# A change to a kernel

A Trainium2 kernel in Tile. Each change is traced through the code before it is run; then its result is given, and at the end why.

## The inputs

From the reference program:

~~~python
D_MODEL = 1024
BATCH = 1
SEQ = 1024
DEPTH = 2
N_A_LAYERS = DEPTH // 2
N_B_LAYERS = DEPTH - N_A_LAYERS
SSM_WIDTH = D_MODEL
GROUP = 16
N_GROUPS = SSM_WIDTH // GROUP
STATE = 64
DT_MIN = 1e-3
DT_MAX = 1e-1
N_HEADS = 16
HEAD_DIM = D_MODEL // N_HEADS
ATTN_WIDTH = N_HEADS * HEAD_DIM
Q_BLOCK = 128
EPS = 1e-6
kernel_name = "yoco_s5_fox_adaln_hybrid"
_drawn_inputs = setup_inputs
def setup_inputs(seed: int = 0) -> dict:
    key = jax.random.key(seed)
    ks = iter(jax.random.split(key, 40))
    f32 = jnp.float32
    def nrm(shape, scale):
        return scale * jax.random.normal(next(ks), shape, f32)
    D, E, G, P, NA, NB = D_MODEL, SSM_WIDTH, N_GROUPS, STATE, N_A_LAYERS, N_B_LAYERS
    AW, H = ATTN_WIDTH, N_HEADS
    inp = {}
    inp['x'] = nrm((BATCH, SEQ, D), 1.0)
    inp['c'] = nrm((BATCH, D), 1.0)
    inp['a_norm_g'] = 1.0 + nrm((NA, D), 0.02)
    inp['a_mod_w'] = nrm((NA, D, 3 * D), 0.5 * D ** -0.5)
    inp['a_mod_b'] = nrm((NA, 3 * D), 0.02)
    inp['a_w_in'] = nrm((NA, D, 2 * E), D ** -0.5)
    inp['a_log_dt'] = jax.random.uniform(next(ks), (NA, G), f32, math.log(DT_MIN), math.log(DT_MAX))
    inp['a_A_re'] = -0.5 + nrm((NA, G, P), 0.01)
    inp['a_A_im'] = math.pi * jnp.broadcast_to(jnp.arange(P, dtype=f32), (NA, G, P)) + nrm((NA, G, P), 0.01)
    inp['a_B_re'] = nrm((NA, G, P, GROUP), (2 * GROUP) ** -0.5)
    inp['a_B_im'] = nrm((NA, G, P, GROUP), (2 * GROUP) ** -0.5)
    inp['a_C_re'] = nrm((NA, G, GROUP, P), 0.5)
    inp['a_C_im'] = nrm((NA, G, GROUP, P), 0.5)
    inp['a_D'] = nrm((NA, E), 1.0)
    inp['a_w_glu'] = nrm((NA, E, E), E ** -0.5)
    inp['a_b_glu'] = nrm((NA, E), 0.02)
    inp['a_w_out'] = nrm((NA, E, D), E ** -0.5)
    inp['kv_norm_g'] = 1.0 + nrm((D,), 0.02)
    inp['kv_mod_w'] = nrm((D, 2 * D), 0.5 * D ** -0.5)
    inp['kv_mod_b'] = nrm((2 * D,), 0.02)
    inp['kv_w'] = nrm((D, 2 * AW + H), D ** -0.5)
    inp['kv_f_bias'] = jax.random.uniform(next(ks), (H,), f32, 1.0, 4.0)
    inp['k_norm_g'] = 1.0 + nrm((HEAD_DIM,), 0.02)
    inp['b_norm_g'] = 1.0 + nrm((NB, D), 0.02)
    inp['b_mod_w'] = nrm((NB, D, 3 * D), 0.5 * D ** -0.5)
    inp['b_mod_b'] = nrm((NB, 3 * D), 0.02)
    inp['b_w_in'] = nrm((NB, D, 2 * AW), D ** -0.5)
    inp['q_norm_g'] = 1.0 + nrm((NB, HEAD_DIM), 0.02)
    inp['b_w_out'] = nrm((NB, AW, D), AW ** -0.5)
    return inp
def setup_inputs(seed=0):
    import zlib
    import numpy as np
    out = dict(_drawn_inputs(seed))
    spreads = {}
    factors = {'a_norm_g': 8.0,
     'a_mod_b': 7.971,
     'a_A_re': 8.0,
     'a_b_glu': 8.0,
     'kv_norm_g': 8.0,
     'kv_mod_b': 8.0,
     'k_norm_g': 8.0,
     'b_norm_g': 8.0,
     'b_mod_b': 7.332,
     'q_norm_g': 8.0}
    for name, (base, spread) in spreads.items():
        noise = np.random.default_rng([zlib.crc32(name.encode()), seed]).standard_normal(out[name].shape)
        drawn = base * np.exp(spread * noise) if base else spread * noise
        out[name] = jnp.asarray(drawn.astype(out[name].dtype))
    for name, factor in factors.items():
        out[name] = (out[name] * factor).astype(out[name].dtype)
    return out
~~~

## The kernel

This version passes the check below. Parts that the changes do not touch are left out, as marked.

~~~python
import itertools
import math
from contextlib import ExitStack
import numpy as np
import concourse.bass as bass
import concourse.tile as tile
from concourse import mybir
from concourse.bass_utils import run_bass_kernel_spmd
from concourse.masks import make_identity
F32 = mybir.dt.float32
F32R = mybir.dt.float32r
BF16 = mybir.dt.bfloat16
AF = mybir.ActivationFunctionType
ALU = mybir.AluOpType
PSUM = bass.MemoryType.PSUM
DRAM = bass.MemoryType.DRAM
P = 128
D = 1024
KT = D // P
L = 1024
NG = 64
GC = 16
NS = 64
TC = 8
NCH = L // TC
NH = 16
HD = 64
HL = L // 2
EPS = 1e-6
BIG = 1e30
# ... lines 31 to 37 stand in the diff
           (4, 0), (5, 0), (6, 0), (7, 0), (6, 1), (7, 1), (4, 1), (5, 1))
PI_LO = 3.1415925
def trunk(tc, a, out):
    nc = tc.nc
    V, S, G, T, Q = nc.vector, nc.scalar, nc.gpsimd, nc.tensor, nc.sync
    top = ExitStack()
    with top:
        cst = top.enter_context(tc.tile_pool(name="cst", bufs=1))
        wpool = top.enter_context(tc.tile_pool(name="wpool", bufs=2))
        apool = top.enter_context(tc.tile_pool(name="apool", bufs=1))
        dram = top.enter_context(tc.tile_pool(name="dram", bufs=1, space=DRAM))
        pj = top.enter_context(tc.tile_pool(name="pj", bufs=2, space=PSUM))
        modx = ExitStack()
        modp = modx.enter_context(tc.tile_pool(name="modp", bufs=2, side="right"))
        def ctile(shape, nm, dt=F32):
            return cst.tile(shape, dt, name=nm, tag=nm)
# ... lines 54 to 56 left out
        G.memset(onesm, 1.0 / D)
        eps_t = ctile([P, 1], "eps_t")
        G.memset(eps_t, EPS)
        one_t = ctile([P, 1], "one_t")
        G.memset(one_t, 1.0)
        vecs = ctile([P, 98], "vecs")
        c_b = modp.tile([P, D], F32, name="c_b", tag="c_b", bufs=1)
        Q.dma_start(out=c_b, in_=a["c"].broadcast_to([P, D]))
        Q.dma_start(out=vecs, in_=a["vecs"])
        vec, at0 = {}, 0
        for nm, w in (("a_g", 8), ("kv_g", 8), ("b_g", 8), ("b_glu", 8), ("kg", 1), ("qg", 1), ("modb", 64)):
# ... lines 68 to 73 stand in the diff
            hi = wpool.tile(shape, F32R, name="w_hi", tag="w_hi")
            lo = wpool.tile(shape, F32R, name="w_lo", tag="w_lo")
            split(raw, hi, lo, None, l_eng)
# ... lines 77 to 99 stand in the diff
            ps = [pj.tile([P, HL], F32, name=f"pj_{nm}{i}", tag="pj") for i in range(2)]
            for ks in (range(KT - 1), range(KT - 1, KT)):
                for i in range(2):
                    project_part(ps[i], w, act, i, ks)
            return ps
        S.activation(c_b, c_b, AF.Silu)
        mod = ctile([P, 64], "mod")
        def gemv(mw, n):
# ... lines 108 to 116 stand in the diff
                mod_held.append((n, mw))
                mod_next[0] += 1
        def mod_take(behind, keep=0):
            while len(mod_held) > keep:
                n, mw = mod_held.pop(0)
                with tc.issue_after(behind):
                    gemv(mw, n)
        def mod_bias(lo, hi, nm):
            t = ctile([P, hi - lo], nm)
            V.tensor_tensor(out=t, in0=mod[:, lo:hi], in1=vec["modb"][:, lo:hi], op=ALU.add)
            return t
        def mod_scale(lo, hi, g, nm):
            t = mod_bias(lo, hi, nm)
            V.scalar_tensor_tensor(out=t, in0=t, scalar=1.0, in1=g, op0=ALU.add, op1=ALU.mult)
            V.tensor_scalar(out=t, in0=t, scalar1=-0.5, scalar2=None, op0=ALU.mult)
            return t
        def neg2_rsqrt(v, r, ps, o):
            S.activation(v, ps, AF.Identity, bias=eps_t)
            S.activation(r, v, AF.Ln)
            S.activation(r, r, AF.Exp, scale=-0.5)
            V.tensor_tensor(out=v, in0=v, in1=r, op=ALU.mult)
            V.tensor_tensor(out=v, in0=v, in1=r, op=ALU.mult)
            V.scalar_tensor_tensor(out=o, in0=v, scalar=-3.0, in1=r, op0=ALU.add, op1=ALU.mult)
        def modulated(x, k, i, s, sh, act, pool=None, l_eng=None):
            sl = slice(HL * i, HL * i + HL)
            h = pool.tile([P, HL], F32, name="hmod", tag="hmod", bufs=2) if pool else x[k][:, sl]
            S.activation(act[0][k][i], x[k][:, sl], AF.Identity, scale=s[:, k:k + 1], bias=sh[:, k:k + 1])
            V.tensor_scalar(out=h, in0=x[k][:, sl], scalar1=s[:, k:k + 1], scalar2=sh[:, k:k + 1], op0=ALU.mult, op1=ALU.add)
            (l_eng or V).tensor_tensor(out=act[1][k][i], in0=h, in1=act[0][k][i].bitcast(F32), op=ALU.subtract)
# ... lines 146 to 148 left out
        def y_rows(e):
            return y_d[e].rearrange("(i c) (g k) -> (c g) i k", c=GC, k=NCH)
        l0 = ExitStack()
        with l0:
            s5 = l0.enter_context(tc.tile_pool(name="s5", bufs=1, reuse_waits="tile"))
            x0x = ExitStack()
            xp = x0x.enter_context(tc.tile_pool(name="xp", bufs=1, reuse_waits="tile"))
            pj0 = x0x.enter_context(tc.tile_pool(name="pj0", bufs=1, space=PSUM, reuse_waits="tile"))
            tmp = x0x.enter_context(tc.tile_pool(name="s5tmp", bufs=1, reuse_waits="tile"))
# ... lines 158 to 164 left out
            def tt(o, x, y, op, eng=V):
                return eng.tensor_tensor(out=o, in0=x, in1=y, op=op).ins
            def mul(o, x, y, eng=V):
                return tt(o, x, y, ALU.mult, eng)
            def halves(nm, top_v, bot_v):
                t = (tmp if nm[0] == "s" else s5).tile([P, 1], F32, name=nm, tag=nm)
                G.memset(t[0:64], top_v)
                G.memset(t[64:128], bot_v)
# ... lines 173 to 180 left out
            G.memset(ebase, e32)
            def exp_exact(o, y, t, base):
                G.tensor_tensor(out=o, in0=base, in1=y, op=ALU.pow)
                V.tensor_scalar(out=t, in0=y, scalar1=ecorr, scalar2=1.0, op0=ALU.mult, op1=ALU.add)
# ... lines 185 to 189 left out
            V.tensor_scalar(out=ddt, in0=ident[0:NG, 0:NG], scalar1=dt1, scalar2=None, op0=ALU.mult)
            onest = tmp.tile([NG, P], F32, name="onest")
            G.memset(onest, 1.0)
            dps = pj0.tile([P, NG], F32, name="dps", tag="dps")
            T.matmul(dps[:, 0:NG], onest, ddt, start=True, stop=True)
# ... lines 195 to 202 left out
            q2 = q2x = modp.tile([P, L], F32, name="q2x", tag="q2x", bufs=1)
# ... lines 204 to 206 left out
            s_a, sc1, ga = (ctile([P, 8], nm) for nm in ("s_a", "sc1", "ga"))
            V.tensor_scalar(out=sc1, in0=vec["modb"][:, 8:16], scalar1=1.0, scalar2=None, op0=ALU.add)
            V.tensor_scalar(out=ga, in0=vec["a_g"], scalar1=-0.5, scalar2=None, op0=ALU.mult)
            u01 = [[pj0.tile([P, HL], F32, name=f"u{e}_{c}", tag=f"u{e}_{c}") for c in range(2)] for e in range(2)]
# ... lines 211 to 216 left out
            TOK = (0, 512, 768)
# ... lines 218 to 227 left out
            mps = [pj.tile([P, HL], F32, name=f"msx{i}", tag="pj") for i in range(2)]
            for k in range(KT):
# ... lines 230 to 236 left out
                for i in range(2):
                    hi, xs = act[0][k][i][:, 0:HL], xt[:, HL * i:HL * i + HL]
# ... lines 239 to 249 left out
            raw2 = wpool.tile([P, KT, P], F32, name="w_raw", tag="w_raw", bufs=1)
# ... lines 251 to 253 left out
            for k in range(KT):
                last_mod = mod_tile(k)
                hi, b = act[0][k][1][:, HL:], vec["modb"][:, k:k + 1]
# ... lines 257 to 263 left out
            for i in range(2):
                sl = slice(HL * i, HL * i + HL)
                neg2_rsqrt(vx[:, sl], q2[:, sl], mps[i], q2[:, sl])
            def chunk(w, c, nm):
                ps = pj.tile([P, HL], F32, name=f"{nm}_{c}", tag="pj")
# ... lines 269 to 276 left out
            def u_strip(e, w=None, done=(), ets=()):
# ... lines 278 to 280 left out
                for c in (2, 0, 1):
# ... lines 282 to 289 left out
                    n, k0 = width(c), TOK[c] // TC
# ... lines 291 to 295 left out
            def z_strip(e):
                w = weight_strip(a["a_w_in"][8 + e], [P, KT, P], l_eng=V)
                ez = [s5.tile([P, TC, 64], F32, name=f"ez{i}", tag="et", bufs=3) for i in range(2)]
                for c in (2, 0, 1):
# ... lines 300 to 302 left out
                    n, i, k0 = width(c), TOK[c] // HL, TOK[c] % HL // TC
# ... lines 304 to 422 left out
            s5ps = l0.enter_context(tc.tile_pool(name="s5ps", bufs=1, space=PSUM, reuse_waits="tile"))
            sbm = l0.enter_context(tc.tile_pool(name="sbm", bufs=2, reuse_waits="tile"))
            sb = l0.enter_context(tc.tile_pool(name="sb", bufs=2, reuse_waits="tile"))
# ... lines 426 to 434 left out
            def tables(e, st):
# ... lines 436 to 441 left out
                end = tt(sT, sT, cT, ALU.subtract)
# ... lines 443 to 470 left out
            def turn_in(hb, st):
                ps = s5ps.tile([P, 4, P], F32, name="pin", tag="pin", bufs=1)
                for g in range(4):
                    end = T.transpose(out=ps[:, g, :], in_=st["wm"][:, g].rearrange("p c j -> p (c j)"), identity=ident).ins
# ... lines 475 to 487 left out
            def toeplitz(e, st):
                pk = st["pk"]
                kev = sbm.tile([GC, 8, 8, GC], F32, name="kev", tag="kev", bufs=1)
                for q in range(4):
                    S.activation(kev[:, q:8:4].rearrange("c h m d -> c h (m d)"), pk[32 * q:32 * q + GC], AF.Copy)
                mi = minb[e % 2]
                for j in range(8):
                    Q.dma_start(out=mi[j:P:8, :, j:8, :], in_=kev[:, :, 0:8 - j, :])
            def load_u(e, st):
                st["uu"] = sb.tile([P, 8, NCH], F32, name="uu", tag="uu")
                loaded.append(Q.dma_start(out=st["uu"], in_=u_d[P * e:P * e + P].rearrange("(g c) j k -> (c j) g k", c=GC)).ins)
            def states_in(e, st):
                v1, v2 = big("v1"), big("v2")
                st["v"] = v1, v2
                for hb in range(2):
                    vp_ = s5ps.tile([P, 4, P], F32, name="vps", tag="vps", bufs=2)
                    for g in range(4):
                        end = T.matmul(vp_[:, g, :], st["min"][:, 4 * hb + g, :], st["uu"][:, 4 * hb + g, :], start=True, stop=True).ins
                    S.activation(v1[:, 4 * hb:4 * hb + 4], vp_, AF.Copy)
                swap_halves(v2, v1)
                return end
            def scan(e, st):
                (v1, v2), (cT, sT) = st.pop("v"), st["tab"]
                n1 = NCH - 1
                S.activation(dT[:, :, 1:], dec[:, 8 * e:8 * e + 8].unsqueeze(2).broadcast_to([P, 8, n1]), AF.Copy)
                r1 = st["r1"] = big("r1")
                G.memset(r1[:, :, 0:1], 0.0)
                mul(r1[:, :, 1:], cT[:, :, 1:], v1[:, :, 0:n1])
                mul(v2[:, :, 0:n1], sT[:, :, 1:], v2[:, :, 0:n1])
                tt(r1[:, :, 1:], r1[:, :, 1:], v2[:, :, 0:n1], ALU.add)
                r2, r3 = st["r"] = big("v1"), big("v2")
                end = V.tensor_tensor_scan(out=r2.rearrange("p g k -> p (g k)"), data0=dT.rearrange("p g k -> p (g k)"),
                                           data1=r1.rearrange("p g k -> p (g k)"), initial=0.0, op0=ALU.mult, op1=ALU.add).ins
                swap_halves(r3, r2, Q)
                return end
            def rotate_back(st):
# ... lines 524 to 526 left out
                return tt(r1, r1, sT, ALU.subtract)
            def states_out(e, st):
                r1, moa, uu, mi = st["r1"], st["moa"], st["uu"], minb[e % 2]
                yb = big("r1")
                for hb in range(2):
                    py = s5ps.tile([P, 4, P], F32, name="py", tag="py", bufs=2)
                    for g in range(4):
                        gg = 4 * hb + g
                        T.matmul(py[:, g, :], mi[:, gg].rearrange("p i c -> p (i c)"), uu[:, gg, :], start=True, stop=False)
                        end = T.matmul(py[:, g, :], moa[:, gg, 1:9].rearrange("p i c -> p (i c)"), r1[:, gg, :],
                                       start=False, stop=True).ins
                    S.activation(yb[:, 4 * hb:4 * hb + 4], py, AF.Gelu_apprx_tanh)
                G.dma_start(out=y_d[e], in_=yb.rearrange("p g k -> p (g k)"))
                st.clear()
                return end
            loaded, sts, order = [], [{} for _ in range(KT + 2)], [None, None]
            strips = itertools.chain(*[u_strip(e) for e in range(U_FIRST, KT)], *[z_strip(e) for e in range(KT)])
            def behind(i):
                return ExitStack() if order[i] is None else tc.issue_after(order[i])
            def ve(f, *xs):
                with behind(0):
                    order[0] = f(*xs)
            def te(f, *xs):
                with behind(1):
                    order[1] = f(*xs)
            def unit(n=1):
                for _ in range(n):
                    te(lambda: next(strips, order[1]))
            load_u(0, sts[0])
            unit(2)
# ... lines 557 to 559 left out
            unit()
# ... lines 561 to 564 left out
            unit()
# ... lines 566 to 568 left out
            unit()
            for e in range(KT):
                a_, b_, c_ = sts[e:e + 3]
                more = e + 1 < KT
                ve(scan, e, a_)
                unit()
                if more:
                    load_u(e + 1, b_)
                    te(turn_in, 0, b_)
                    te(taps, e + 1, 0, b_)
                    unit(2)
                    ve(products, e + 1, 1, b_)
                    te(turn_in, 1, b_)
                    te(taps, e + 1, 1, b_)
                    te(states_in, e + 1, b_)
                ve(rotate_back, a_)
                if more:
# ... lines 586 to 592 stand in the diff
            unit(99)
            def part(t, i):
                return t[:, :, 64 * i:64 * i + 64]
            def jk(t):
                return t.rearrange("p (j k) -> p j k", j=TC)
            def kj(t):
                return t.rearrange("p (k j) -> p j k", j=TC)
            def split_part(y, k, i):
                S.activation(jk(act[0][k][i]), part(y, i), AF.Copy)
                V.tensor_tensor(out=jk(act[1][k][i]), in0=part(y, i), in1=jk(act[0][k][i].bitcast(F32)), op=ALU.subtract)
            act = act_tiles()
            yls = []
            for k in range(KT):
                pool, tag = ((s5, "bb"), (s5, "bbs"), (s5, "x1m"), (s5, "x2m"), (sbm, "min_"), (s5, "ut"), (sb, "uu"), (sb, "uu"))[k]
                yls.append(pool.tile([P, TC, NCH], F32, name=f"yl{k}", tag=tag, bufs=2 if tag == "uu" else 1))
                with tc.issue_after(loaded[-1]):
                    last_y = Q.dma_start(out=yls[k], in_=y_rows(k)).ins
            for i in range(2):
                for k in range(KT - 1):
                    split_part(yls[k], k, i)
            for i in range(2):
                split_part(yls[KT - 1], KT - 1, i)
            wg = [weight_strip(a["a_w_glu"][e], [P, KT, P], V) for e in range(2)]
            psg = project_late(wg[0], act, "g0_")
        x1_d = dram.tile([D, L], F32, name="x1_d", tag="x1_d")
        mwp = modx.enter_context(tc.tile_pool(name="mwp", bufs=4, side="right", reuse_waits="tile"))
# ... lines 619 to 624 stand in the diff
            ypx = ExitStack()
            yp = ypx.enter_context(tc.tile_pool(name="yp", bufs=1, reuse_waits="tile"))
            wk = l0b.enter_context(tc.tile_pool(name="wk", bufs=2, side="right", reuse_waits="tile"))
            yd = {}
# ... lines 629 to 634 stand in the diff
                sl = slice(HL * i, HL * i + HL)
# ... lines 636 to 645 stand in the diff
                    sg_end = S.activation(sg, psg[i], AF.Sigmoid, bias=vec["b_glu"][:, 0:1]).ins
                with tc.issue_after(sg_end):
# ... lines 648 to 654 stand in the diff
                mod_take(gated, 2)
            act = act_tiles()
            for i in range(2):
                for k in range(KT):
# ... lines 659 to 665 stand in the diff
            for e, i in OUT_SEQ:
                sl = slice(HL * i, HL * i + HL)
                if e not in held:
# ... lines 669 to 680 stand in the diff
                if seen[i] == 0:
                    acc[i] = sq
                elif seen[i] < KT - 1:
                    G.tensor_tensor(out=acc[i], in0=acc[i], in1=sq, op=ALU.add)
                else:
                    if i == 0:
                        with tc.issue_after(sq_end):
                            S.preload_act_table_set("natural_log_exp_and_others")
                    mps = pj.tile([P, HL], F32, name=f"ms1_{i}", tag="pj")
                    T.matmul(mps, onesm, acc[i], start=True, stop=False)
                    T.matmul(mps, onesm, sq, start=False, stop=True)
                    v, r = wk.tile([P, HL], F32, name="rv1", tag="zs"), wk.tile([P, HL], F32, name="rr1", tag="sg")
                    neg2_rsqrt(v, r, mps, q2[:, sl])
                seen[i] += 1
        v_d = dram.tile([L, NH, 2 * HD], F32, name="v_d", tag="v_d")
# ... lines 696 to 698 left out
        l1a = ExitStack()
        with l1a:
            hp = l1a.enter_context(tc.tile_pool(name="hp", bufs=2, reuse_waits="tile"))
            nhalf = hp.tile([P, 4], F32, name="nhalf", tag="nhalf", bufs=1)
            G.memset(nhalf, -0.5)
            s_kv = mod_scale(32, 40, vec["kv_g"], "s_kv")
            sh_kv = mod_bias(24, 32, "sh_kv")
            act = act_tiles()
# ... lines 707 to 714 stand in the diff
                wide_dma.append(Q.dma_start(out=raw, in_=src).ins)
                wh = wv.tile([P, KT, 256 + NH], F32R, name="wvh", tag="wvh")
                wl = wv.tile([P, KT, 256 + NH], F32R, name="wvl", tag="wvl")
                S.activation(wh[:, :, 0:256], raw, AF.Copy)
                V.tensor_tensor(out=wl[:, :, 0:256], in0=raw, in1=wh[:, :, 0:256].bitcast(F32), op=ALU.subtract)
                if f_src is not None:
                    rf = wv.tile([P, KT, NH], F32, name="rf", tag="rf", bufs=1)
                    Q.dma_start(out=rf, in_=f_src)
                    split(rf, wh[:, :, 256:], wl[:, :, 256:], V, V)
                return wh, wl
            def token_tile(w, t, nv=256):
                wh, wl = w
                ps = psa.tile([P, 512], F32, name="tkps", tag="psa")
                i, c0 = t // 4, P * (t % 4)
                n = 0
                for k in range(KT):
                    hh, ll = act[0][k][i][:, c0:c0 + P], act[1][k][i][:, c0:c0 + P]
                    for at, wt in ((hh, wh), (hh, wl), (ll, wh)):
                        T.matmul(ps[:, 0:nv], at, wt[:, k, 0:nv], start=(n == 0), stop=(n == 3 * KT - 1))
                        n += 1
                return ps
            flog = wv.tile([P, KT, NH], F32, name="flog", tag="flog", bufs=1)
# ... lines 737 to 749 stand in the diff
                sq = hp.tile([P, 4, HD], F32, name="hsq", tag="hsq")
                ms = hp.tile([P, 4], F32, name="hms", tag="hms", bufs=3)
                pv = ps[:, 0:256].rearrange("p (h d) -> p h d", d=HD)
                S.activation(sq, pv, AF.Square)
                V.tensor_reduce(out=ms, in_=sq, op=ALU.add, axis=mybir.AxisListType.X)
                G.tensor_scalar(out=ms, in0=ms, scalar1=1.0 / HD, scalar2=EPS, op0=ALU.mult, op1=ALU.add)
                G.tensor_tensor(out=ms, in0=ms, in1=nhalf, op=ALU.pow)
                nt = hp.tile([P, 4, HD], F32, name="hnt", tag="hnt", bufs=5)
                last_nt.append(V.tensor_tensor(out=nt, in0=pv, in1=ms.unsqueeze(2).broadcast_to([P, 4, HD]), op=ALU.mult).ins)
                return nt
            def qk_half(nts, gain, pr0, i, dst):
                for pp in range(2):
                    tr = psb.tile([P, 4, P], F32, name="trps", tag="psb")
                    for t in range(4):
                        T.transpose(out=tr[:, t, :], in_=nts[t][:, 2 * pp:2 * pp + 2, :].rearrange("p h d -> p (h d)"), identity=ident)
                    tv = tr.rearrange("p t q -> p (t q)")
                    kh = hp.tile([P, HL], F32R, name="kh", tag="kh")
                    kl = hp.tile([P, HL], F32R, name="kl", tag="kl")
                    S.activation(kh, tv, AF.Copy, scale=gain)
                    last_kl.append(V.scalar_tensor_tensor(out=kl, in0=tv, scalar=gain, in1=kh.bitcast(F32),
                                                          op0=ALU.mult, op1=ALU.subtract).ins)
                    for a_, x in ((0, kh), (1, kl)):
                        Q.dma_start(out=dst[a_, P * (pr0 + pp):P * (pr0 + pp) + P, HL * i:HL * i + HL], in_=x.bitcast(F32))
            def forget_gates():
                last = 0.0
                for i in range(2):
                    ft = hp.tile([NH, HL], F32, name="ft", tag="kh")
                    fa = hp.tile([NH, HL], F32, name="fa", tag="kl")
                    ps = psb.tile([P, 512], F32, name="fps", tag="psb")
                    for t in range(4):
                        T.transpose(out=ps[0:NH, P * t:P * t + P], in_=flog[:, 4 * i + t, :], identity=ident)
                    S.activation(ft, ps[0:NH, :], AF.Identity, bias=fb_t)
                    V.scalar_tensor_tensor(out=fa, in0=ft, scalar=-1.0, in1=ft, op0=ALU.mult, op1=ALU.max)
                    S.activation(fa, fa, AF.Exp, scale=-1.0)
                    S.activation(fa, fa, AF.Ln, bias=one_t[0:NH])
                    V.scalar_tensor_tensor(out=fa, in0=ft, scalar=0.0, in1=fa, op0=ALU.min, op1=ALU.subtract)
                    V.tensor_tensor_scan(out=ft, data0=one_t[0:NH].broadcast_to([NH, HL]), data1=fa,
                                         initial=last, op0=ALU.mult, op1=ALU.add)
                    last = ft[:, HL - 1:HL]
# ... lines 789 to 794 stand in the diff
                    mod_take(last_nt[-1])
                    s_b = mod_scale(48, 56, vec["b_g"], "s_b")
                    sh_b = mod_bias(40, 48, "sh_b")
                    gate_b = mod_bias(56, 64, "gate_b")
                    V.tensor_scalar(out=gate_b, in0=gate_b, scalar1=0.5, scalar2=None, op0=ALU.mult)
                    act = act_tiles()
                    for i in range(2):
                        for k in range(KT):
                            with tc.issue_after(k0_end):
                                modulated(x1, k, i, s_b, sh_b, act, None, G if k % 3 == 1 else V)
                    lx.close()
                    modx.close()
                    at0 = top.enter_context(tc.tile_pool(name="at0", bufs=2, side="right", reuse_waits="tile"))
                    o_t = [at0.tile([P, L], F32, name=f"o_t{e}", tag=f"o_t{e}", bufs=1) for e in range(2)]
                src = a["kvq_w"]
                base = {"v": 0, "k": 4, "q": 8}[kind]
                ws = [wide(src[base + n0 + d], a["kv_wf"] if job == "v0" and d == 0 else None) for d in range(2)]
                for i in range(2):
                    for d in range(2):
                        nts = []
                        for t in range(4 * i, 4 * i + 4):
                            if kind == "v":
                                end = v_tile(n0 + d, ws[d], t)
# ... lines 818 to 829 stand in the diff
                    k0_end = last_kl[-1]
        wvx.close()
        op = top.enter_context(tc.tile_pool(name="op", bufs=1, reuse_waits="tile"))
        o_t += [op.tile([P, L], F32, name=f"o_t{e}", tag=f"o_t{e}") for e in range(2, KT)]
        at_ = top.enter_context(tc.tile_pool(name="at", bufs=2, reuse_waits="tile"))
        msk = at0.tile([P, P], BF16, name="msk", tag="msk", bufs=1)
        G.memset(msk, 0.0)
        G.affine_select(out=msk, in_=msk, compare_op=ALU.is_ge, fill=BIG, base=0, pattern=[[-1, P]], channel_multiplier=1)
        idb = at0.tile([P, P], BF16, name="idb", tag="idb", bufs=1)
        V.tensor_copy(out=idb, in_=ident)
        def head(n):
            kk = at0.tile([P, 2, L], F32R, name="kk", tag="kk")
            for r in range(2):
                G.dma_start(out=kk[HD * r:HD * r + HD], in_=k_d[:, HD * n:HD * n + HD, :].rearrange("a d t -> d a t"))
            qs = at0.tile([P, L], F32R, name="qs", tag="qs")
            for r in range(2):
                G.dma_start(out=qs[HD * r:HD * r + HD], in_=q_d[r, HD * n:HD * n + HD, :])
            vhl = at0.tile([P, KT, P], F32R, name="vhl", tag="vhl")
            G.dma_start(out=vhl, in_=v_d[:, n, :].rearrange("(t p) f -> p t f", p=P))
# ... lines 849 to 867 stand in the diff
            for qi in range(2):
                i = 2 * c + qi
                nk = P * (i + 1)
                qsl = qs[:, P * i:P * i + P]
                pr = (at0 if c < 2 else at_).tile([P, 256 * c + 256], F32, name="pr", tag=f"pr{c}")
                mx = None
                cut = nk if nk <= 512 else max(nk - 512, 512) if nk != 640 else 384
                for lo, hi in ((0, cut), (cut, nk))[:2 if nk > 512 else 1]:
                    w_ = hi - lo
                    wm_ = max(w_, 256)
                    last = hi == nk
                    sp = psb.tile([P, 512], F32, name="sp", tag="psb")
                    T.matmul(sp[:, 0:wm_], qsl, kk[:, 0, lo:lo + wm_], start=True, stop=False)
                    T.matmul(sp[:, 0:wm_], qsl, kk[:, 1, lo:lo + wm_], start=False, stop=not last)
                    if last:
                        T.matmul(sp[:, w_ - P:w_], idb, msk, start=False, stop=True)
                    m0, mx = mx, at0.tile([P, 1], F32, name="mx", tag="mx", bufs=8)
                    V.tensor_tensor_reduce(out=pr[:, lo:hi], in0=sp[:, 0:w_], in1=fb[:, lo:hi], scale=1.0,
                                           scalar=3e38 if m0 is None else m0, op0=ALU.add, op1=ALU.min, accum_out=mx)
                sm = at0.tile([P, 1], F32, name="sm", tag="sm", bufs=8)
                S.activation(pr[:, 0:nk], pr[:, 0:nk], AF.Exp, scale=-1.0, bias=mx, accum_out=sm)
                V.reciprocal(out=sm, in_=sm)
                G.tensor_scalar(out=pr[:, 0:nk], in0=pr[:, 0:nk], scalar1=sm, scalar2=0.0,
                                op0=ALU.mult, op1=ALU.add)
                prs.append(pr)
            return prs
        def values(n, hd, c, prs):
            kk, qs, vhl, fb = hd
            p, h = n // 2, n % 2
            hs = slice(64 * h, 64 * h + 64)
            os_ = slice(64 * (1 - h), 64 * (1 - h) + 64)
            nb = 2 * c + 2
            ov = pj.tile([P, 256], F32, name="ov", tag="pj")
            for b0 in range(0, nb, 4):
# ... lines 902 to 904 left out
                if b1 == nb:
                    G.memset(pth[:, b1 - b0 - 1, 0:P].bitcast(F32), 0.0)
                    G.memset(ptl[:, b1 - b0 - 1, 0:P].bitcast(F32), 0.0)
                for qi in range(2):
                    m = min(b1, 2 * c + qi + 1) - b0
                    tp = psa.tile([P, 4, P], F32, name="tp", tag="psa")
                    for b in range(m):
                        T.transpose(out=tp[:, b, :], in_=prs[qi][:, P * (b0 + b):P * (b0 + b) + P], identity=ident)
                    dst = slice(P * qi, P * qi + P)
                    S.activation(pth[:, 0:m, dst], tp[:, 0:m, :], AF.Copy)
                    V.tensor_tensor(out=ptl[:, 0:m, dst], in0=tp[:, 0:m, :],
                                    in1=pth[:, 0:m, dst].bitcast(F32), op=ALU.subtract)
                for b in range(b0, b1):
                    T.matmul(ov, vhl[:, b, :], pth[:, b - b0, :], start=(b == 0), stop=False)
                    end = T.matmul(ov, vhl[:, b, :], ptl[:, b - b0, :], start=False, stop=(b == nb - 1)).ins
            ob = at_.tile([P, 256], F32, name="ob", tag="ob")
            S.activation(ob[hs], ov[os_], AF.Copy)
            if (p, c // 2) not in ocs:
                ocs[p, c // 2] = at_.tile([P, HL], F32, name="oc", tag="oc", bufs=3)
            cl = slice(256 * (c % 2), 256 * (c % 2) + 256)
            V.tensor_tensor(out=ocs[p, c // 2][hs, cl], in0=ov[hs], in1=ob[hs], op=ALU.add)
            return end
# ... lines 927 to 937 left out
        wf, parked, act2, done = {}, {}, [], set((k, 0) for k in range(KT - 2))
        def split_o(k, i):
            split(o_t[k][:, HL * i:HL * i + HL], act2[0][k][i], act2[1][k][i])
        def residual(e, i, park=False):
            xr = at_.tile([P, HL], F32, name="xr2", tag="park" if park else "oc", bufs=2 if park else 3)
            Q.dma_start(out=xr, in_=x1_d[P * e:P * e + P, HL * i:HL * i + HL])
            return xr
        def gated(ps, e, xr):
            V.scalar_tensor_tensor(out=xr, in0=ps, scalar=gate_b[:, e:e + 1], in1=xr, op0=ALU.mult, op1=ALU.add)
        def final(ps, e, i):
            xr = parked.pop((e, i)) if (e, i) in parked else residual(e, i)
            gated(ps, e, xr)
            Q.dma_start(out=out[P * e:P * e + P, HL * i:HL * i + HL], in_=xr)
# ... lines 951 to 957 stand in the diff
            act2.extend(act_tiles())
            wf_(0), wf_(1)
            for k in range(KT - 2):
                for i in range(2):
                    split_o(k, i)
            for i in range(2):
                ps = f_tile(0, i)
                for k in range(KT - 2):
                    project_part(ps, wf_(0), act2, i, (k,), 0, KT - 3)
# ... lines 967 to 972 stand in the diff
                    while (k, 0) not in done:
                        yield
                    project_part(ps, wf_(e), act2, 0, (k,))
                    yield
                final(ps, e, 0)
                if e == 1:
                    ps = f_tile(0, 0)
                    for k in (KT - 2, KT - 1):
# ... lines 981 to 993 stand in the diff
        ends = []
        for j, (n, c) in enumerate(steps):
            if j + LOOK < len(steps):
                pend.append(ahead(j + LOOK))
            ends.append(values(n, hds[n], c, pend.pop(0)))
            with tc.issue_after(ends[j]):
                some_fill(Z_STEP if j < 60 else Z_END)
            p, h = n // 2, n % 2
            if h and c % 2:
                sl = slice(HL * (c // 2), HL * (c // 2) + HL)
                G.tensor_tensor(out=o_t[p][:, sl], in0=o_t[p][:, sl], in1=ocs.pop((p, c // 2)), op=ALU.mult)
                done.add((p, c // 2))
# ... lines 1006 to 1009 left out
        project_part(psl, wf_(1), act2, 1, range(KT - 1))
        ps = f_tile(0, 1)
        project_part(ps, wf_(0), act2, 1, (KT - 2, KT - 1), KT - 2)
        final(ps, 0, 1)
        project_part(psl, wf_(1), act2, 1, (KT - 1,))
        final(psl, 1, 1)
        for e in range(2, KT):
            for i in range(int(e < F_ROWS), 2):
                final(project(wf_(e), act2, i, f"f{e}_{i}"), e, i)
def pack(inp):
# ... lines 1020 to 1023 left out
    def cols(v):
        return v.reshape(-1, P).T
# ... lines 1026 to 1030 left out
    modw = np.concatenate([f["a_mod_w"][0].T, f["kv_mod_w"].T, f["b_mod_w"][0].T], 0)
    modb = np.concatenate([f["a_mod_b"][0], f["kv_mod_b"], f["b_mod_b"][0]])
    d = dict(
        xT=f["x"][0].T.reshape(KT, P, L).transpose(1, 0, 2),
# ... lines 1035 to 1040 left out
        A_re=f["a_A_re"][0].T, A_im=f["a_A_im"][0].T, log_dt=f["a_log_dt"][0].reshape(NG, 1),
        B_re=f["a_B_re"][0].transpose(1, 0, 2), B_im=f["a_B_im"][0].transpose(1, 0, 2),
        C_re=f["a_C_re"][0].transpose(2, 0, 1), C_im=f["a_C_im"][0].transpose(2, 0, 1),
        D=np.pad(f["a_D"].reshape(KT, 2, 4, GC).transpose(2, 3, 0, 1), ((0, 0), (0, 32 - GC), (0, 0), (0, 0))).reshape(P, 2 * KT),
# ... lines 1045 to 1048 left out
        b_wz=strips(f["b_w_in"][0][:, D:]), b_w_out=strips(f["b_w_out"][0]),
    )
    return {k: np.ascontiguousarray(v) for k, v in d.items()}
def kernel(**inputs):
# ... lines 1053 to 1060 left out
    return np.ascontiguousarray(np.asarray(r.results[0]["out_0_dram"]).T).reshape(1, L, D)
~~~

## The check

Each version is built for the chip and then run in the instruction-level simulator with its race detector on. The run must end, and the outputs must be finite and agree with the reference within bounds. A version can fail by a data race, a semaphore race, a deadlock, NaN or inf, wrong values, a read of memory that it has not written, or a refusal by the build. The simulator fills memory that was never written with NaN and refuses most reads of bytes that still belong to an earlier tile. Tile gives a tile its slot at its first write; tiles of one tag take their slots in the order in which the code first writes them, while other ready work may be reordered; a deadlock over slots is found when the kernel is built.

## Change 1, to the kernel above

~~~diff
--- before.py
+++ after.py
@@ -31,7 +31,7 @@
 MAGIC = 12582912.0
 LOOK = 2
 U_FIRST = 4
-F_ROWS, Z_END = 2, 2
+F_ROWS, Z_END = 3, 4
 Z_FIRST, Z_STEP = 8, 2
 ORDER = ((0, 0), (0, 1), (0, 2), (0, 3), (1, 0), (1, 1), (1, 2), (1, 3))
 OUT_SEQ = ((0, 0), (1, 0), (0, 1), (1, 1), (2, 0), (2, 1), (3, 0), (3, 1),
@@ -68,6 +68,7 @@
             vec[nm] = vecs[:, at0:at0 + w]
             at0 += w
         fb_t = ctile([NH, 1], "fb_t")
+        parts = [None] * 2
         def weight_strip(src, shape, l_eng=None, pool=None):
             raw = (pool or wpool).tile(shape, F32, name="w_raw", tag="w_raw", bufs=2 if pool else 1)
             Q.dma_start(out=raw, in_=src)
@@ -77,23 +78,24 @@
             return hi, lo
         def copy_on(eng, o, i):
             if eng is S:
-                S.activation(o, i, AF.Copy)
+                return S.activation(o, i, AF.Copy)
             elif eng is G:
                 G.tensor_scalar(out=o, in0=i, scalar1=1.0, scalar2=0.0, op0=ALU.mult, op1=ALU.add)
             else:
                 V.tensor_copy(out=o, in_=i)
         def split(x, hi, lo, h_eng=None, l_eng=None):
-            copy_on(h_eng or S, hi, x)
-            (l_eng or V).tensor_tensor(out=lo, in0=x, in1=hi.bitcast(F32), op=ALU.subtract)
+            h = copy_on(h_eng or S, hi, x)
+            parts[:] = h, (l_eng or V).tensor_tensor(out=lo, in0=x, in1=hi.bitcast(F32), op=ALU.subtract)
         def act_tiles(more=0):
             return [[[apool.tile([P, HL + more * i], F32R, name=f"a{p}{k}_{i}", tag=f"a{p}{k}_{i}") for i in range(2)]
                      for k in range(KT)] for p in "HL"]
         def project_part(ps, w, act, half, ks, k0=0, k1=KT - 1):
             for k in ks:
                 for n, (wt, at) in enumerate(((0, 0), (0, 1), (1, 0))):
-                    T.matmul(ps, w[wt][:, k, :], act[at][k][half], start=(k == k0 and n == 0), stop=(k == k1 and n == 2))
-        def project(w, act, half, nm):
-            ps = pj.tile([P, HL], F32, name="pj_" + nm, tag="pj")
+                    m = T.matmul(ps, w[wt][:, k, :], act[at][k][half], start=(k == k0 and n == 0), stop=(k == k1 and n == 2)).ins
+            return m
+        def project(w, act, half, nm, pool=None, tag="pj"):
+            ps = (pool or pj).tile([P, HL], F32, name="pj_" + nm, tag=tag)
             project_part(ps, w, act, half, range(KT))
             return ps
         def project_late(w, act, nm):
@@ -108,9 +110,9 @@
             V.tensor_tensor_reduce(out=mw, in0=mw, in1=c_b, scale=1.0, scalar=0.0,
                                    op0=ALU.mult, op1=ALU.add, accum_out=mod[:, n:n + 1])
         mod_next, mod_held = [2 * KT], []
-        def mod_load(behind):
+        def mod_load(behind, end=5 * KT):
             n = mod_next[0]
-            if n < 64:
+            if n < end:
                 mw = mwp.tile([P, D], F32, name="modw", tag="modw")
                 with tc.issue_after(behind):
                     Q.dma_start(out=mw, in_=a["modw"][n])
@@ -586,7 +588,7 @@
                     toeplitz(e + 1, b_)
                     ve(tables, e + 1, b_)
                 if e % 2 == 0 or not more:
-                    unit(1 if more else 2)
+                    unit(1 if more else 3)
                 if e + 2 < KT:
                     ve(products, e + 2, 0, c_)
                 te(states_out, e, a_)
@@ -619,6 +621,7 @@
         lx = ExitStack()
         xnp = lx.enter_context(tc.tile_pool(name="xnp", bufs=1, side="right", reuse_waits="tile"))
         x1 = [xnp.tile([P, L], F32, name=f"x1_{k}", tag=f"x1_{k}") for k in range(KT)]
+        psa = top.enter_context(tc.tile_pool(name="psa", bufs=3, space=PSUM, side="right", reuse_waits="tile"))
         l0b = ExitStack()
         wvx = ExitStack()
         with l0b:
@@ -629,6 +632,7 @@
             q2p = yp.tile([P, 2, TC, 64], F32, name="q2p")
             S.activation(q2p, q2x.rearrange("p (h k j) -> p h j k", h=2, j=TC), AF.Copy)
             yt = [yp.tile([P, TC, NCH], F32, name=f"yt{k}", tag=f"yt{k}") for k in range(KT)]
+            last_q = last_y
             for e, i in [(e, i) for e in range(KT - 2) for i in range(2)] + [(e, i) for i in range(2) for e in (KT - 2, KT - 1)]:
                 if i == 0 and e >= 2:
                     wg.append(weight_strip(a["a_w_glu"][e], [P, KT, P], V, wk))
@@ -636,10 +640,11 @@
                 zt = wk.tile([P, HL], F32, name="zt2", tag="zt2")
                 zs = wk.tile([P, HL], F32, name="zs", tag="zs")
                 sg = wk.tile([P, HL], F32, name="sg", tag="sg")
-                with tc.issue_after(last_y):
+                with tc.issue_after(last_q):
                     last_q = Q.dma_start(out=zt, in_=z_d[P * e:P * e + P, i]).ins
                     if i == 0:
-                        last_q = Q.dma_start(out=yt[e], in_=y_rows(e)).ins
+                        with tc.issue_after(last_q):
+                            last_q = Q.dma_start(out=yt[e], in_=y_rows(e)).ins
                 mod_load(last_q)
                 V.tensor_tensor(out=jk(zt), in0=jk(zt), in1=q2p[:, i], op=ALU.mult)
                 if e == 0:
@@ -648,7 +653,7 @@
                     S.activation(zs, zt, AF.Sigmoid, bias=biz[:, e:e + 1])
                 V.scalar_tensor_tensor(out=zs, in0=zt, scalar=biz[:, e:e + 1], in1=zs, op0=ALU.add, op1=ALU.mult)
                 if e:
-                    ps = project(wg[e], act, i, f"g{e}_{i}")
+                    ps = project(wg[e], act, i, f"g{e}_{i}", psa, "psa")
                     S.activation(sg, ps, AF.Sigmoid, bias=vec["b_glu"][:, e:e + 1])
                 V.tensor_tensor(out=zs, in0=sg, in1=zs, op=ALU.mult)
                 gated = V.tensor_tensor(out=part(yt[e], i), in0=part(yt[e], i), in1=jk(zs), op=ALU.mult).ins
@@ -659,7 +664,6 @@
                     split_part(yt[k], k, i)
             ypx.close()
             wv = wvx.enter_context(tc.tile_pool(name="wv", bufs=2, reuse_waits="tile"))
-            psa = top.enter_context(tc.tile_pool(name="psa", bufs=3, space=PSUM, side="right", reuse_waits="tile"))
             psb = top.enter_context(tc.tile_pool(name="psb", bufs=3, space=PSUM, side="right", reuse_waits="tile"))
             gate_a = mod_bias(16, 24, "gate_a")
             held, acc, seen = {}, [None] * 2, [0, 0]
@@ -669,12 +673,13 @@
                     if len(held) == 2:
                         del held[min(held, key=lambda n: held[n][0])]
                     held[e] = (len(seen) + sum(seen), weight_strip(a["a_w_out"][e], [P, KT, P], V, wk))
+                    last_part = parts[1].ins
                 xr = wk.tile([P, HL], F32, name="xr", tag="zt2")
                 xd = Q.dma_start(out=xr, in_=a["xT"][:, e, sl]).ins
                 mod_load(xd)
-                ps = project(held[e][1], act, i, f"o{e}_{i}")
+                ps = project(held[e][1], act, i, f"o{e}_{i}", psa, "psa")
                 mod_take(V.scalar_tensor_tensor(out=kj(x1[e][:, sl]), in0=jk(ps), scalar=gate_a[:, e:e + 1], in1=kj(xr),
-                                                op0=ALU.mult, op1=ALU.add).ins, 2)
+                                                op0=ALU.mult, op1=ALU.add).ins, max(0, min(2, len(mod_held) - 1)))
                 G.dma_start(out=x1_d[P * e:P * e + P, sl], in_=x1[e][:, sl])
                 sq = wk.tile([P, HL], F32, name="sq1", tag="sg" if seen[i] else "zs" if i else "acc", bufs=1 if seen[i] == 0 and i == 0 else 2)
                 sq_end = S.activation(sq, x1[e][:, sl], AF.Square).ins
@@ -707,8 +712,9 @@
             for i in range(2):
                 sl = slice(HL * i, HL * i + HL)
                 for k in range(KT):
-                    (G if k % 2 else V).tensor_tensor(out=x1[k][:, sl], in0=x1[k][:, sl], in1=q2[:, sl], op=ALU.mult)
-                    modulated(x1, k, i, s_kv, sh_kv, act, xnp, G if k % 3 == 1 else V)
+                    with tc.issue_after(last_part):
+                        V.tensor_tensor(out=x1[k][:, sl], in0=x1[k][:, sl], in1=q2[:, sl], op=ALU.mult)
+                        modulated(x1, k, i, s_kv, sh_kv, act, xnp)
             wide_dma, last_kl, last_nt = [], [], []
             def wide(src, f_src=None):
                 raw = wv.tile([P, KT, 256], F32, name="wvr", tag="wvr", bufs=1)
@@ -737,13 +743,13 @@
             def v_tile(qd, w, t):
                 nv = 256 + (NH if qd == 0 else 0)
                 ps = token_tile(w, t, nv)
-                vt = wv.tile([P, 4, 2, HD], F32R, name="vt", tag="vt")
+                vt = hp.tile([P, 4, 2, HD], F32R, name="vt", tag="kh" if t % 2 else "kl")
                 pv = ps[:, 0:256].rearrange("p (h d) -> p h d", d=HD)
                 S.activation(vt[:, :, 0, :], pv, AF.Copy)
                 vl = V.tensor_tensor(out=vt[:, :, 1, :], in0=pv, in1=vt[:, :, 0, :].bitcast(F32), op=ALU.subtract).ins
                 if qd == 0:
                     V.tensor_copy(out=flog[:, t, :], in_=ps[:, 256:nv])
-                Q.dma_start(out=v_d[P * t:P * t + P, 4 * qd:4 * qd + 4, :], in_=vt.rearrange("p h a d -> p h (a d)").bitcast(F32))
+                G.dma_start(out=v_d[P * t:P * t + P, 4 * qd:4 * qd + 4, :], in_=vt.rearrange("p h a d -> p h (a d)").bitcast(F32))
                 return vl
             def qk_tile(w, t):
                 ps = token_tile(w, t)
@@ -789,6 +795,20 @@
                     Q.dma_start(out=f_d[:, HL * i:HL * i + HL], in_=ft)
             qgm = ctile([P, 1], "qgm")
             V.tensor_scalar(out=qgm, in0=vec["qg"], scalar1=-HD ** -0.5, scalar2=None, op0=ALU.mult)
+            def z_strips_b():
+                w = weight_strip(a["b_wz"][0], [P, KT, P], l_eng=G)
+                for p in range(KT):
+                    w1 = weight_strip(a["b_wz"][p + 1], [P, KT, P], l_eng=G) if p + 1 < KT else None
+                    for i in range(2):
+                        sl = slice(HL * i, HL * i + HL)
+                        ps = pj.tile([P, HL], F32, name=f"zb{p}_{i}", tag="pj")
+                        for k in range(KT):
+                            yield project_part(ps, w, act, i, (k,))
+                        S.activation(o_t[p][:, sl], ps, AF.Tanh, scale=0.5)
+                        V.scalar_tensor_tensor(out=o_t[p][:, sl], in0=o_t[p][:, sl], scalar=1.0, in1=ps, op0=ALU.add, op1=ALU.mult)
+                    w = w1
+            z_fill = z_strips_b()
+            last_half = ExitStack()
             for j, job in enumerate(("v0", "v2", "k0", "k2", "q0", "q2")):
                 kind, n0 = job[0], int(job[1])
                 if job == "q0":
@@ -818,12 +838,18 @@
                             else:
                                 nts.append(qk_tile(ws[d], t))
                                 end = last_nt[-1]
-                            if t % 2:
+                            if t % 2 and job != "v0":
                                 mod_take(end, 1)
-                                mod_load(wide_dma[-1])
+                                mod_load(wide_dma[-1], 8 * KT)
                         if kind != "v":
                             gain = vec["kg"] if kind == "k" else qgm
+                            if job == "q2" and i and d:
+                                for _ in range(Z_FIRST):
+                                    with tc.issue_after(last_nt[-3]):
+                                        behind_z = next(z_fill)
+                                last_half.enter_context(tc.issue_after(behind_z))
                             qk_half(nts, gain, 2 * (n0 + d), i, k_d if kind == "k" else q_d)
+                last_half.close()
                 if job == "v0":
                     forget_gates()
                 elif job == "k0":
@@ -849,19 +875,6 @@
             fb = at0.tile([P, L], F32, name="fb", tag="fb")
             Q.dma_start(out=fb, in_=f_d[n:n + 1, :].broadcast_to([P, L]))
             return kk, qs, vhl, fb
-        def z_strips_b():
-            w = weight_strip(a["b_wz"][0], [P, KT, P], l_eng=G)
-            for p in range(KT):
-                w1 = weight_strip(a["b_wz"][p + 1], [P, KT, P], l_eng=G) if p + 1 < KT else None
-                for i in range(2):
-                    sl = slice(HL * i, HL * i + HL)
-                    ps = pj.tile([P, HL], F32, name=f"zb{p}_{i}", tag="pj")
-                    for k in range(KT):
-                        project_part(ps, w, act, i, (k,))
-                        yield
-                    S.activation(o_t[p][:, sl], ps, AF.Tanh, scale=0.5)
-                    V.scalar_tensor_tensor(out=o_t[p][:, sl], in0=o_t[p][:, sl], scalar=1.0, in1=ps, op0=ALU.add, op1=ALU.mult)
-                w = w1
         def scores(hd, c):
             kk, qs, vhl, fb = hd
             prs = []
@@ -951,7 +964,13 @@
         def f_tile(e, i, pool=None):
             return (pool or pj).tile([P, HL], F32, name=f"f{e}_{i}", tag="psb" if pool else "pj")
         def wf_(e):
-            if e not in wf:
+            if e == 2 and e not in wf:
+                w = at0.tile([P, 2, KT, P], F32R, name="wf2", tag="kk")
+                raw = wpool.tile([P, KT, P], F32, name="w_raw", tag="w_raw", bufs=1)
+                Q.dma_start(out=raw, in_=a["b_w_out"][e])
+                wf[e] = w[:, 0], w[:, 1]
+                split(raw, *wf[e])
+            elif e not in wf:
                 wf[e] = weight_strip(a["b_w_out"][e], [P, KT, P], G if e < 2 else V)
             return wf[e]
         def first_rows():
@@ -967,6 +986,7 @@
                     yield
                 parked[0, i] = residual(0, i, True)
                 gated(ps, 0, parked[0, i])
+            wf_(2)
             for e in range(1, F_ROWS):
                 ps = f_tile(e, 0)
                 for k in range(KT):
@@ -981,13 +1001,13 @@
                         project_part(ps, wf_(0), act2, 0, (k,), KT - 2)
                         yield
                     final(ps, 0, 0)
-        fill = itertools.chain(z_strips_b(), first_rows())
+        fill = itertools.chain(z_fill, first_rows())
         def some_fill(m):
             for _ in range(m):
                 next(fill, None)
         pend = []
         for j in range(LOOK):
-            with tc.issue_after(last_nt[-3]):
+            if j:
                 some_fill(Z_FIRST)
             pend.append(ahead(j))
         some_fill(Z_FIRST)
~~~

### Trace

1. Hunks in order.
   - `F_ROWS, Z_END` go from 2, 2 to 3, 4.
   - New list `parts`. `copy_on` returns its ScalarE instruction and `split` records into `parts`.
   - `project_part` returns its last matmul. `project` gains `pool` and `tag`.
   - `mod_load` gets a limit `end=5 * KT`.
   - The last S5 trip runs `unit(3)`.
   - `psa` (3 PSUM banks) opens earlier.
   - The gated loop chains its loads by `last_q`; glu and out projections use tag `psa`. `mod_take`'s keep changes, and `last_part` is noted.
   - The kv modulation moves to VectorE.
   - `vt` moves from `wv` to `hp` tags `kh`/`kl`, and its store moves to the GpSimd queue.
   - `z_strips_b` moves up, and eight of its steps run before the last `qk_half`.
   - `mod_load` and `mod_take` skip job v0.
   - `wf_(2)` takes a `kk` slot in `at0`.
   - The first `pend` trip has no fill.

2. Does `parts` ever yield None where `.ins` is taken? Only `parts[1]` is read, and it is the result of the subtract. `last_part` follows `weight_strip(..., V, wk)`, and the first OUT trip has `held` empty, so the name is bound. It lies on VectorE and precedes the edges that name it, so these edges run forward.

3. Are the PSUM banks still eight? `psa` opens after `with l0` has ended, so `s5ps` and `pj0` are closed. `pj` has 2, `psa` 3 and later `psb` 3, which makes 8. Each `psa` tile is [P, 512] F32 = 2 KiB, one bank. The earlier S5 banks are reused behind tile waits.

4. Are all modulation columns produced before they are read? A column that was never written would be NaN.
   - The gated loop has 16 trips: loads 16..31, keep 2, so 16..29 are taken. `gate_a` reads 16:24, covered.
   - In OUT, trip 1 loads 32: held 3, keep `min(2, 2)` = 2, one taken.
   - Trip 8 loads 39. Trip 9 loads nothing: held 2, keep 1, one taken. Trip 10: held 1, keep 0, the last is taken.
   - So 16..39 are all written before `s_kv` (32:40) and `sh_kv` (24:32).

5. Columns 40..63 are the next question. Jobs v2, k0 and k2 each have 16 tiles, 8 of them with odd `t`, so 8 loads each: 24 loads, exactly 40..63. `mod_take(end, 1)` comes before each load, so at most 2 are held against 4 `modw` slots. At q0, `mod_take(last_nt[-1])` empties the list before `s_b` (48:56), `sh_b` and `gate_b`. `modx.close()` then finds no open tile, and later `mod_load` calls see n = 64.

6. Can the `last_q` chain form a cycle? zt of trip n+1 follows zt or yt of trip n on the same queue. zt has 2 slots and is freed by VectorE work of trip n-1, whose inputs were loaded earlier. The `modw` loads hang behind `last_q`, but the chain does not hang on them. No edge points backwards.

7. The `vt` tags: [P, 4, 2, 64] is 512 words, as is `kh` [P, 512]. With even `t` the tag is `kl`, with odd `t` it is `kh`, two slots each. `forget_gates` puts `ft` in `kh` and `fa` in `kl`. `last` reads the first `ft` while the second takes the other slot, so it is alive. v2's tiles wait for the `f_d` stores, which need nothing later. The GpSimd store has F32 on both sides through the bitcast, so no cast. `v_d` is a tracked tile, so the load of `vhl` waits for it.

8. The moved z generator: which `act` and `o_t` does it see? Both are looked up when it runs. In q2, `act` is the tile set made in q0 by `modulated(..., s_b, sh_b, ...)`, and `o_t` has entries 0 and 1. Eight calls issue k = 0..7 of strip (0, 0); the evacuation into `o_t[0]` runs on the ninth. `o_t` grows to eight before the 33rd call, since `o_t +=` follows the jobs directly.

9. Can `issue_after(behind_z)` deadlock? The last `qk_half` transposes wait for the eighth z matmul. That one needs `act` (written in q0), the b_wz strips and a `pj` slot. `w_hi`/`w_lo` were last held by glu strips 0 and 1, long consumed; `pj` was last held by the two ms1 tiles, already evacuated. The lo parts on GpSimd need only the load and the hi copy. None of these needs the transposes. The inner `issue_after(last_nt[-3])` names a VectorE instruction, and the eight calls trace no VectorE work, so it adds nothing. `last_half.close()` ends the block.

10. Fill counts: formerly 3 × 8 = 24 before the steps; now 8 in q2, 8 at j = 1 and 8 after, again 24. The z strips have 8 × 2 × 8 = 128 yields, so `first_rows` starts at call 129, at j = 52.

11. `wf_(2)`: does a `kk` slot fit, and does it come free? [P, 2, 8, 128] is 2048 words, as is kk [P, 2, 1024]. The call comes after 12 yields of `first_rows`, call 141, at j = 58. `ahead(60)` precedes that fill. The order of `steps` is in left-out lines. If it goes head by head, head 15's `kk` has been requested and head 14's scores are all traced.
   If the last two heads alternate, a slot frees after head 14's last scores, traced at j = 60. Row 2's first matmul is call 151 at the earliest, in the fill of j = 61, after `ahead(63)`. So its `pj` tile comes later than every score in code, and no score waits for it. The two `wpool` slots stay with rows 0 and 1, which are used to the end.

12. Do rows and columns add up? Row 2, half 0 is finished in `first_rows`; the last loop runs `range(int(e < 3), 2)`, so only half 1 for e = 2, and both for e ≥ 3. Rows 0 and 1 are done by name. With 160 calls against 158 yields plus spins on `done`, leftover work depends on a drain in lines 1006 to 1009, which are left out. The old counts were 152 against 150 plus spins.

13. `unit(3)` takes one more item from `strips` under the same TensorE order chain, and `unit(99)` still drains it. The kv multiply on VectorE is an ordinary SBUF operation; `q2` stays in `modp`, open until q0.

14. Weighing. Every new name is written before it is read, the modulation columns are covered exactly, and the tag sizes match. The riskiest access is `wf2` in tag `kk`, closed by `ahead(j + LOOK)` coming before the fill in each trip. The forecast is a pass, with a slot deadlock at the build as the remaining risk.

Verdict before the run: it passes the check (chance of passing: 85 in 100).

### Result

The version passed the check. It also gave the right result on a Trainium2 chip.

## Why change 1 passed

A near version read memory that it had not written, or went out of bounds:

~~~text
RuntimeError: Attempt to read data for sbuf tensor mod_89 (id: 13) accessed memory that's partially uninitialized
~~~

From that version to this one:

~~~diff
--- before.py
+++ after.py
@@ -680,5 +680,5 @@
                 ps = project(held[e][1], act, i, f"o{e}_{i}", psa, "psa")
                 mod_take(V.scalar_tensor_tensor(out=kj(x1[e][:, sl]), in0=jk(ps), scalar=gate_a[:, e:e + 1], in1=kj(xr),
-                                                op0=ALU.mult, op1=ALU.add).ins, 2)
+                                                op0=ALU.mult, op1=ALU.add).ins, max(0, min(2, len(mod_held) - 1)))
                 G.dma_start(out=x1_d[P * e:P * e + P, sl], in_=x1[e][:, sl])
                 sq = wk.tile([P, HL], F32, name="sq1", tag="sg" if seen[i] else "zs" if i else "acc", bufs=1 if seen[i] == 0 and i == 0 else 2)
~~~

The change could most easily have broken at `s_kv = mod_scale(32, 40, vec["kv_g"], "s_kv")`, which reads eight columns of `mod` right after the OUT loop. The new limit `end=5 * KT` stops loading at column 39, and `gemv` writes each of these eight columns only when `mod_take` pops it.

The gated loop loads 16..31 and pops 16..29. OUT trips 1 to 8 load 32..39 and pop 30..37, leaving 38 and 39 held. In the passing version, `max(0, min(2, len(mod_held) - 1))` gives keep 1 on trip 9 and keep 0 on trip 10, so both are popped before `s_kv`.

The near version differs only there: with keep `2`, nothing more is popped. `s_kv` then reads 38 and 39 unwritten, which fits "tensor mod_89 ... partially uninitialized". The message names the tensor but not the reader; `s_kv` is the likely one. The earlier kernel also kept 2, but its limit of 64 let OUT load 32..47 and pop 30..45, which covered 32:40.

The deciding rule, that each column must be written before it is read, comes from the code and from the message.

The trace in hindsight. The forecast was right. Step 4 decided it: its counts recompute (16..29 popped, then 38 on trip 9 and 39 on trip 10), and the near run shows what a fixed keep of 2 does. Step 9 is false in "`w_hi`/`w_lo` were last held by glu strips 0 and 1": `weight_strip` takes both from `wpool` whatever `pool` is, so the last holders are `a_w_out` strips of the OUT loop, 4 and 5 by `OUT_SEQ`. They are consumed too. Its "eighth z matmul" is also miscounted: `project_part` traces three matmuls a call, so `behind_z` is the last of 24. Its finding stands. Step 11 rested on the left-out order of `steps`, and step 12 on a left-out drain. The pass settles both doubts, and the slot deadlock kept open in step 14, for this version.

To carry over. When a change limits how many items a load-and-hold list takes in, count what is still held when loading stops, and check that a later take empties it before the first read of the last item's result.
